# A change to a kernel

A Trainium2 kernel in Tile. Each change is traced through the code before it is run; then its result is given, and at the end why.

## The inputs

From the reference program:

~~~python
D_MODEL = 2048
BATCH = 1
SEQ = 256
DEPTH = 2
DEC_BATCH = 1
DEC_SEQ = 64
PAST_LEN = 256
CHUNK = 64
N_EVEN = (DEPTH + 1) // 2
N_ODD = DEPTH // 2
EPS = 1e-6
SSM_HEAD_DIM = 64
SSM_INNER = D_MODEL
SSM_HEADS = SSM_INNER // SSM_HEAD_DIM
SSM_GROUPS = 4
SSM_STATE = 128
SSM_CONV = 4
SSM_CONV_DIM = SSM_INNER + 2 * SSM_GROUPS * SSM_STATE
ATT_HEAD_DIM = 64
ATT_INNER = D_MODEL
ATT_HEADS = ATT_INNER // ATT_HEAD_DIM
ATT_KV_HEADS = 8
ATT_GROUP = ATT_HEADS // ATT_KV_HEADS
KV_DIM = ATT_KV_HEADS * ATT_HEAD_DIM
WINDOW = 128
CONV_WIDTH = 2 * D_MODEL
SHORT_CONV = 3
EVEN_PROJ = 2 * SSM_INNER + 2 * SSM_GROUPS * SSM_STATE + SSM_HEADS + 2 * ATT_INNER + 2 * KV_DIM
EVEN_MIX = SSM_INNER + ATT_INNER
kernel_name = "hybrid_ssd_swa_shortconv_stream_step"
_drawn_inputs = setup_inputs
def setup_inputs(seed: int = 0) -> dict:
    key = jax.random.key(seed)
    ks = jax.random.split(key, 32)
    def nrm(k, shape, s=1.0):
        return s * jax.random.normal(k, shape, jnp.float32)
    D = D_MODEL
    dt0 = jnp.exp(jax.random.uniform(ks[13], (N_EVEN, SSM_HEADS), jnp.float32, math.log(1e-3), math.log(1e-1)))
    return {
        'x_prompt': nrm(ks[0], (BATCH, SEQ, D)),
        'x_sample': nrm(ks[1], (DEC_BATCH, DEC_SEQ, D)),
        'c_prompt': nrm(ks[2], (BATCH, D)),
        'c_sample': nrm(ks[3], (DEC_BATCH, D)),
        'cache_k': nrm(ks[4], (N_EVEN, DEC_BATCH, WINDOW, ATT_KV_HEADS, ATT_HEAD_DIM)),
        'cache_v': nrm(ks[5], (N_EVEN, DEC_BATCH, WINDOW, ATT_KV_HEADS, ATT_HEAD_DIM)),
        'state_conv_a': nrm(ks[6], (N_EVEN, DEC_BATCH, SSM_CONV - 1, SSM_CONV_DIM)),
        'state_ssm': nrm(ks[7], (N_EVEN, DEC_BATCH, SSM_HEADS, SSM_HEAD_DIM, SSM_STATE), 0.1),
        'state_conv_c': nrm(ks[8], (N_ODD, DEC_BATCH, SHORT_CONV - 1, CONV_WIDTH)),
        'w_ada': nrm(ks[9], (DEPTH, D, 3 * D), D ** -0.5),
        'b_ada': nrm(ks[10], (DEPTH, 3 * D), 0.01),
        'norm_pre': 1.0 + nrm(ks[11], (DEPTH, D), 0.1),
        'norm_post': 1.0 + nrm(ks[12], (DEPTH, D), 0.1),
        'w_in_even': nrm(ks[14], (N_EVEN, D, EVEN_PROJ), D ** -0.5),
        'conv_a_w': nrm(ks[15], (N_EVEN, SSM_CONV, SSM_CONV_DIM), SSM_CONV ** -0.5),
        'conv_a_b': nrm(ks[16], (N_EVEN, SSM_CONV_DIM), 0.1),
        'dt_bias': dt0 + jnp.log(-jnp.expm1(-dt0)),
        'a_log': jnp.log(jax.random.uniform(ks[17], (N_EVEN, SSM_HEADS), jnp.float32, 1.0, 16.0)),
        'd_skip': 1.0 + nrm(ks[18], (N_EVEN, SSM_HEADS), 0.1),
        'norm_ssm': 1.0 + nrm(ks[19], (N_EVEN, SSM_INNER), 0.1),
        'sinks': nrm(ks[20], (N_EVEN, ATT_HEADS)),
        'w_out_even': nrm(ks[21], (N_EVEN, EVEN_MIX, D), EVEN_MIX ** -0.5),
        'w_in_odd': nrm(ks[22], (N_ODD, D, 4 * CONV_WIDTH), D ** -0.5),
        'conv_c_w': nrm(ks[23], (N_ODD, SHORT_CONV, CONV_WIDTH), SHORT_CONV ** -0.5),
        'w_out_odd': nrm(ks[24], (N_ODD, CONV_WIDTH, D), CONV_WIDTH ** -0.5),
    }
def setup_inputs(seed=0):
    import zlib
    import numpy as np
    out = dict(_drawn_inputs(seed))
    spreads = {}
    factors = {'sinks': 8.0}
    for name, (base, spread) in spreads.items():
        noise = np.random.default_rng([zlib.crc32(name.encode()), seed]).standard_normal(out[name].shape)
        drawn = base * np.exp(spread * noise) if base else spread * noise
        out[name] = __import__('jax').numpy.asarray(drawn.astype(out[name].dtype))
    for name, factor in factors.items():
        out[name] = (out[name] * factor).astype(out[name].dtype)
    return out
~~~

## The kernel

This version passes the check below. Parts that the changes do not touch are left out, as marked.

~~~python
from contextlib import ExitStack
import concourse.bass as bass
import concourse.tile as tile
from concourse import mybir
from concourse.masks import make_identity
from concourse._compat import with_exitstack
F32 = mybir.dt.float32
F32R = mybir.dt.float32r
I32 = mybir.dt.int32
AF = mybir.ActivationFunctionType
ALU = mybir.AluOpType
AX = mybir.AxisListType
PSUM = bass.MemoryType.PSUM
D = 2048
KT = D // 128
TP, TS = 256, 64
T = TP + TS
NH = 32
NEG = -1.0e30
EPS = 1e-6
LOOK = 2
# ... lines 22 to 43 stand in the diff
    psm = ctx.enter_context(tc.tile_pool(name="psm", bufs=3, space=PSUM))
    pss = ctx.enter_context(tc.tile_pool(name="pss", bufs=4, space=PSUM))
    psa = ctx.enter_context(tc.tile_pool(name="psa", bufs=1, space=PSUM))
    dram = ctx.enter_context(tc.tile_pool(name="dram", bufs=1, space=bass.MemoryType.DRAM))
    wk = ctx.enter_context(tc.tile_pool(name="wk", bufs=2))
    ev = ExitStack()
    sp = [ev.enter_context(tc.tile_pool(name="spe", bufs=SPE)), 512]
    def gtile(name, dt=F32):
        return act.tile([128, 4, T], dt, tag="G", name=name)
    def stile(shape, name):
        t = sp[0].tile([128, sp[1]], F32, tag="S", name=name)
        n = 1
        for d in shape[1:]:
            n *= d
        t = t[:, 0:n]
        if len(shape) == 3:
            t = t.rearrange("p (a b) -> p a b", a=shape[1])
        return t[0 : shape[0]]
    def mmps(name):
        return psm.tile([128, T], F32, tag="mm", name=name)
    def sps(shape, name):
        return pss.tile(shape, F32, tag="sm", name=name)
    def load(name, ap, pool=None, eng=None):
        t = (pool or const).tile(list(ap.shape), F32, name=name)
        (eng or nc.sync).dma_start(t, ap)
# ... lines 69 to 82 stand in the diff
    gpre = load("gpre", i["gpreT"], eng=G)
    gpost = load("gpost", i["gpostT"], eng=G)
# ... lines 85 to 90 stand in the diff
    G.affine_select(tri, ones, pattern=[[1, 128]], base=0, channel_multiplier=-1, compare_op=ALU.is_ge, fill=0.0)
    cs = const.tile([128, KT, 32], F32, name="cs")
    V.memset(cs, 0.0)
    S.activation(cs[:, :, 0:2], cT, AF.Silu)
    ep = ev.enter_context(tc.tile_pool(name="ep", bufs=1))
    fold = ep.tile([128, 64], F32, name="fold")
    V.tensor_tensor(fold, ident[:, 0:64], ident[:, 64:128], op=ALU.add)
    es = const.tile([128, 2, 32], F32, name="es")
    V.memset(es, 0.0)
    for s in range(2):
        V.memset(es[:, s, s : s + 1], 1.0)
    jobs, tasks, wait = [], [], [0]
    side = {"gen": None, "rate": 0.0, "due": 0.0}
    def tick():
        if side["gen"]:
            side["due"] += side["rate"]
            while side["due"] >= 1.0:
                side["due"] -= 1.0
                if next(side["gen"], None) is None:
                    side["gen"] = None
                    break
        if tasks:
            wait[0] -= 1
            if wait[0] <= 0:
                step()
    def step():
        w = next(tasks[0], None)
        if w is None:
            tasks.pop(0)
            w = 1
        wait[0] = w
    def run():
        for _ in jobs.pop(0)():
            tick()
    def flush():
        while jobs:
            run()
    def finish_tasks():
        while tasks:
            step()
    def finish_side():
# ... lines 132 to 152 stand in the diff
                    ps = get()
                    xh, xl = h[0][kt // 4][:, kt % 4, :], h[1][kt // 4][:, kt % 4, :]
                    PE.matmul(ps, lhsT=wh[:, n, :], rhs=xh, start=st, stop=False)
                    PE.matmul(ps, lhsT=wh[:, n, :], rhs=xl, start=False, stop=False)
                    PE.matmul(ps, lhsT=wl[:, n, :], rhs=xh, start=False, stop=en)
                    if then:
                        then(ps)
                    if m % 4 == 3:
                        yield
            jobs.append(mm)
            while len(jobs) > LOOK:
                run()
    def once(name, make=mmps):
        got = []
        def get():
            if not got:
                got.append(make(name))
            return got[0]
        return get
    def unit(src, name, h, then):
        get = once("p" + name)
        block(src, "w" + name, [(get, k, k == 0, k == 15, then if k == 15 else None) for k in range(16)], h)
    def pair(src, name, h, k0, then):
        en = []
        for n in range(2):
            get = once(f"p{name}{n}")
            en += [(get, k0 + k, k == 0, k == 7, then[n] if k == 7 else None) for k in range(8)]
        block(src, "w" + name, en, h)
    mod = [const.tile([128, 3, KT, 2], F32, name=f"mod{l}") for l in range(2)]
    ada_ps = {}
    def ada_pe(l, b, sub, make=None, end=True, raw=None):
        if sub == 0:
            ada_ps[b] = make(f"adap{b}")[:, 0:128] if make else psa.tile([128, 128], F32, tag="ada", name=f"adap{l}_{b}")
        ps = ada_ps[b]
        w = raw
        if raw is None:
            w = wp.tile([128, 4, 512], F32, tag="w", name=f"adaw{l}_{b}_{sub}")
            nc.sync.dma_start(w, i["wada"][l, b, sub])
        for k in range(4):
            kt = 4 * sub + k
            for q in range(4):
                PE.matmul(ps[32 * q : 32 * q + 32, :], lhsT=cs[:, kt, :],
                          rhs=(w[k] if raw else w[:, k, :])[:, 128 * q : 128 * q + 128],
# ... lines 196 to 209 stand in the diff
        acc = None
        for n, (l, b, kt) in enumerate(kts):
            fetch(n + AHEAD)
            w = raw.pop(n)
            if kt == 0:
                acc = [stile([128, 512], f"adac{l}_{b}_{s}") for s in range(2)]
            for s in range(2):
                c = cs[:, kt, s : s + 1]
                if kt == 0:
                    V.tensor_scalar(acc[s], w, c, None, op0=ALU.mult)
                else:
                    V.scalar_tensor_tensor(acc[s], w, c, acc[s], op0=ALU.mult, op1=ALU.add)
            if kt == 15:
                ps = psa.tile([128, 128], F32, tag="ada", name=f"adap{l}_{b}")
                for s in range(2):
# ... lines 225 to 235 stand in the diff
        else:
            PE.matmul(pt[:, 0:64], lhsT=row, rhs=fold, start=True, stop=True)
        got = pt.rearrange("p (q s) -> p q s", q=4)[:, :, 0:2]
        if one is not None:
            for m in range(2):
                V.tensor_scalar(mod[0][:, m, one, :], got[:, m, :], bada[:, 0, m, one : one + 1],
                                gpre[:, 0, one : one + 1] if m else 1.0, op0=ALU.add, op1=ALU.mult)
        elif b < 8:
            dst = mod[l][:, 0:2, 2 * b : 2 * b + 2, :]
            bia = bada[:, l, 0:2, 2 * b : 2 * b + 2]
            V.tensor_tensor(dst, got.rearrange("p (m t) s -> p m t s", m=2),
                            bia.unsqueeze(3).to_broadcast([128, 2, 2, 2]), op=ALU.add)
            V.tensor_tensor(dst[:, 1], dst[:, 1],
                            gpre[:, l, 2 * b : 2 * b + 2].unsqueeze(2).to_broadcast([128, 2, 2]),
                            op=ALU.mult)
        else:
            t0 = 4 * (b - 8)
            dst = mod[l][:, 2, t0 : t0 + 4, :]
            V.tensor_tensor(dst, got, bada[:, l, 2, t0 : t0 + 4].unsqueeze(2).to_broadcast([128, 4, 2]),
                            op=ALU.add)
            V.tensor_tensor(dst, dst, gpost[:, l, t0 : t0 + 4].unsqueeze(2).to_broadcast([128, 4, 2]),
                            op=ALU.mult)
    TB = ((0, 0, 128), (128, 0, 128), (192, 64, 64))
    def rstd(ps, n, name, table=False, base=None):
        v = wk.tile([128, 3], F32, tag="rv", name=name + "v")
        vh = wk.tile([128, 3], F32, tag="rh", name=name + "h")
        y = wk.tile([128, 3], F32, tag="ry", name=name + "y")
        t = wk.tile([128, 3], F32, tag="rt", name=name + "t")
        if base is None:
            V.tensor_scalar(v, ps, 1.0 / n, EPS, op0=ALU.mult, op1=ALU.add)
            V.tensor_scalar(vh, ps, -0.5 / n, -0.5 * EPS, op0=ALU.mult, op1=ALU.add)
        else:
            V.scalar_tensor_tensor(v, ps, 1.0 / n, base, op0=ALU.mult, op1=ALU.add)
            V.tensor_scalar(vh, v, -0.5, None, op0=ALU.mult)
        if table:
            S.activation(t, v, AF.Sqrt)
            V.reciprocal(y, t)
        else:
            V.tensor_scalar(t.bitcast(I32), v.bitcast(I32), 1, None, op0=ALU.logical_shift_right)
            V.tensor_scalar(y.bitcast(I32), t.bitcast(I32), -1.0, float(0x5F3759DF), op0=ALU.mult, op1=ALU.add)
        for _ in range(1 if table else 3):
            V.tensor_tensor(t, y, y, op=ALU.mult)
            V.tensor_tensor(t, t, vh, op=ALU.mult)
            V.scalar_tensor_tensor(y, t, 1.5, y, op0=ALU.add, op1=ALU.mult)
        dg = wk.tile([128, 3, 128], F32, tag="dg", name=name + "d", bufs=1)
        pb = sps([128, T], name + "b")
        for b, (t0, c0, n_) in enumerate(TB):
            V.tensor_scalar(dg[:, b, :], ident, y[:, b : b + 1], None, op0=ALU.mult)
            PE.matmul(pb[:, t0 + c0 : t0 + c0 + n_], lhsT=ones, rhs=dg[:, b, c0 : c0 + n_], start=True, stop=True)
        return pb
    def by_token(acc, name, one):
        ps = sps([128, 3], name)
        for b, (t0, _, _) in enumerate(TB):
            PE.matmul(ps[:, b : b + 1], lhsT=acc[:, t0 : t0 + 128], rhs=one, start=True, stop=True)
        return ps
    def mean(ps, n, name):
        b = wk.tile([128, 3], F32, tag="rb", name=name)
        V.tensor_scalar(b, ps, 1.0 / n, EPS, op0=ALU.mult, op1=ALU.add)
        return b
    def sumsq(acc, t, first, name):
        sq = stile([128, T], name)
        S.activation(sq, t, AF.Square)
        if first:
            V.tensor_copy(acc, sq)
        else:
            V.tensor_tensor(acc, acc, sq, op=ALU.add)
    def modulate(xt, rs, l, k0, nk, h):
        for kt in range(k0, k0 + nk):
            g, k = kt // 4, kt % 4
            if k == 0:
                h[0].append(gtile(f"hh{l}_{g}", F32R))
                h[1].append(gtile(f"hl{l}_{g}", F32R))
            t = stile([128, T], f"mt{l}_{kt}")
            for s, a, b in SEGS:
                sc, sh = mod[l][:, 1, kt, s : s + 1], mod[l][:, 0, kt, s : s + 1]
                hi = h[0][g][:, k, a:b]
                V.scalar_tensor_tensor(t[:, a:b], xt[g][:, k, a:b], sc, rs[:, a:b], op0=ALU.mult, op1=ALU.mult)
# ... lines 313 to 360 stand in the diff
                                         ("sinksT", "convaw", "convab", "dskipT", "normssm", "cprev"))
    dtb = ep.tile([64, 1], F32, name="dtb")
    alog = ep.tile([128, NH], F32, name="alog")
    def load_later():
        for p in range(4):
            G.dma_start(kT[p][:, 256:384], i["cachekT"][:, p, :])
        G.dma_start(vt[2], i["cachev"])
        G.memset(dtb, 0.0)
        G.dma_start(dtb[0:32], i["dtb"])
        for t, n in ((sinks, "sinksT"), (cw, "convaw"), (cb, "convab"), (dskip, "dskipT"), (nssm, "normssm"),
                     (cprev, "cprev")):
            G.dma_start(t, i[n])
        G.dma_start(alog, i["alog"].to_broadcast([128, NH]))
    nca = ep.tile([128, 24, 2, 3], F32, name="nca")
    h0 = ([], [])
# ... lines 376 to 401 stand in the diff
            a = dst = acc[g][:, u, :]
        elif g % 2 == 0:
            a = dst = qps[g // 2 - 1][:, :, u, :]
            ps = ps.rearrange("p (c t) -> p c t", c=5)
        else:
# ... lines 407 to 413 stand in the diff
                V.tensor_tensor(kT[u][:, d0 : d0 + s1 - s0], ps[:, s0:s1], a[:, s0:s1], op=ALU.add)
            gate = G.dma_start(o["nk"][:, u, 0, :], kT[u][:, 128:256])
            if u == 0:
                with tc.issue_after(gate.ins):
                    load_later()
            G.dma_start(o["nk"][:, u, 1, :], kT[u][:, 320:448])
            return
        if end and g == 1:
# ... lines 422 to 497 stand in the diff
    side["rate"] = RATE_A
    CH = (
        (0, 0, 64, 0, ((0, 64),)),
        (64, 0, 128, 0, ((0, 128),)),
        (128, 0, 192, 0, ((0, 128), (1, 64))),
        (192, 64, 192, 64, ((0, 128), (1, 128))),
        (256, 256, 192, 0, ((2, 128), (3, 64))),
    )
    STEPS = (((0, 0, 0), (1, 0, 64), (2, 1, 0)), ((3, 0, 0), (4, 1, 0)))
    yah, yal = [None] * 4, [None] * 4
    held, queued = [], [0, 1]
    def attention(p):
        qp, gp = qps.pop(p), gps.pop(p)
        S.activation(gp, gp, AF.Silu)
        ya = gtile(f"ya{p}")
        sk = sinks[:, p, :]
        def scores(st):
            ss = [[sps([128, 2, 256], f"s{p}_{st}{m}{h}") for h in range(2)] for m in range(2)]
            for c, m, c1 in STEPS[st]:
                q0, k0, nk, c0, vb = CH[c]
                for u in range(2):
                    for h in range(2):
                        PE.matmul(ss[m][h][:, u, c1 + c0 : c1 + c0 + nk],
                                  lhsT=qp[64 * h : 64 * h + 64, c, 2 * u : 2 * u + 2, :],
                                  rhs=kT[p][64 * h : 64 * h + 64, k0 : k0 + nk], start=True, stop=True)
            pr = [[stile([128, 2, 256], f"pr{p}_{st}{m}{h}") for h in range(2)] for m in range(2)]
            nc_ = len(STEPS[st])
            mx = wk.tile([128, 3, 4], F32, tag="mx", name=f"mx{p}_{st}")
            pe = wk.tile([128, 3, 4], F32, tag="es", name=f"es{p}_{st}")
            sm = wk.tile([128, 3, 4], F32, tag="sum", name=f"sum{p}_{st}")
            skb = sk.unsqueeze(1).to_broadcast([128, nc_, 4])
            for j, (c, m, c1) in enumerate(STEPS[st]):
                a = c1 + CH[c][3]
                for h in range(2):
                    V.tensor_reduce(mx[:, j, 2 * h : 2 * h + 2], ss[m][h][:, :, a : a + CH[c][2]], axis=AX.X, op=ALU.max)
# ... lines 533 to 535 left out
            V.tensor_tensor(pe, skb, mx, op=ALU.add)
            for j, (c, m, c1) in enumerate(STEPS[st]):
                a = c1 + CH[c][3]
                for u in range(4):
                    S.activation(pr[m][u // 2][:, u % 2, a : a + CH[c][2]], ss[m][u // 2][:, u % 2, a : a + CH[c][2]],
                                 AF.Exp, bias=mx[:, j, u : u + 1], scale=0.125, accum_out=sm[:, j, u : u + 1])
                if CH[c][3]:
                    for h in range(2):
                        G.memset(pr[m][h][:, :, c1:a], 0.0)
            S.activation(pe, pe, AF.Exp)
            V.tensor_tensor(sm, sm, pe, op=ALU.add)
            V.reciprocal(sm, sm)
            for j, (c, m, c1) in enumerate(STEPS[st]):
                a, nk = c1 + CH[c][3], CH[c][2]
                for h in range(2):
                    x = pr[m][h][:, :, a : a + nk]
                    V.tensor_tensor(x, x, sm[:, j, 2 * h : 2 * h + 2].unsqueeze(2).to_broadcast([128, 2, nk]),
                                    op=ALU.mult)
            return pr
        def turn(st, pr):
            pts = {}
            for c, m, c1 in STEPS[st]:
                for n, (_, kk) in enumerate(CH[c][4]):
                    pp = sps([128, 4, 128], f"pt{p}_{c}{n}")
                    for u in range(4):
                        PE.transpose(pp[0:kk, u, :], pr[m][u // 2][:, u % 2, c1 + 128 * n : c1 + 128 * n + kk], ident)
                    pt = stile([128, 4, 128], f"pts{p}_{c}{n}")
                    if (c + n) % 2 == 0:
                        S.activation(pt[0:kk], pp[0:kk], AF.Copy)
                    else:
                        V.tensor_copy(pt[0:kk], pp[0:kk])
                    pts[c, n] = pt
            return pts
        def values(st, pts):
            po = psa.tile([128, 2, 4, 64], F32, tag="ada", name=f"o{p}_{st}")
            po = [po[:, 0], po[:, 1]]
            if len(STEPS[st]) > 2:
                po.append(mmps(f"o{p}_{st}c")[:, 0:256].rearrange("p (u t) -> p u t", u=4))
            for j, (c, _, _) in enumerate(STEPS[st]):
# ... lines 575 to 606 left out
    for p in range(2, 4):
        qps[p] = act.tile([128, 5, 4, 64], F32, tag="G", name=f"q{p}")
        gps[p] = gtile(f"g{p}")
        for r in range(8):
            def then(ps, p=p, r=r):
                if r < 4:
                    S.activation(qps[p][:, :, r, :], ps.rearrange("p (c t) -> p c t", c=5), AF.Copy)
                else:
                    S.activation(gps[p][:, r - 4, :], ps, AF.Copy)
                if r == 7:
                    queued.append(p)
                    tasks.append(attention(p))
            unit(wie[8 * p - 16 + r], f"q{p}{r}", h0, then)
    BL = ((0, 128), (128, 128), (256, 64))
# ... lines 621 to 632 left out
    def time_steps(dtr):
# ... lines 634 to 636 left out
        for b, (t0, nt) in enumerate(BL):
# ... lines 638 to 641 left out
        s_ = stile([128, 3, NH], "sps")
        q_ = stile([128, 3, NH], "spq")
        S.activation(e_, dt, AF.Abs)
        S.activation(e_, e_, AF.Exp, scale=-1.0)
        V.tensor_scalar(s_, e_, 2.0, None, op0=ALU.add)
        V.reciprocal(s_, s_)
        V.tensor_tensor(s_, s_, e_, op=ALU.mult)
        V.tensor_tensor(q_, s_, s_, op=ALU.mult)
# ... lines 650 to 653 left out
        V.tensor_tensor(e_, e_, s_, op=ALU.mult)
        V.scalar_tensor_tensor(dt, dt, 0.0, e_, op0=ALU.max, op1=ALU.add)
# ... lines 656 to 671 left out
        for b, (t0, nt) in enumerate(BL):
            PE.matmul(atp[:, t0 : t0 + nt], lhsT=dta[0:nt, b, :], rhs=tri[0:nt, 0:nt], start=True, stop=True)
        at = stile([32, T], "acumT")
        V.tensor_copy(at, atp)
        G.dma_start(acs_t, at)
        for b, (t0, nt) in enumerate(BL):
            G.dma_start(acs_b[b, :, 0:nt], at[:, t0 : t0 + nt])
    def dt_unit(src, h, then):
        w = wp.tile([128, 16, 128], F32, tag="w", name="wdt")
        nc.sync.dma_start(w, src)
        get = once("pdt")
        for hf in range(2):
            wh = wp.tile([128, 8, 128], F32R, tag="wh", name=f"wdt{hf}")
# ... lines 685 to 687 left out
            def mm(hf=hf, wh=wh):
                ps = get()
                for n in range(8):
                    kt = 8 * hf + n
# ... lines 692 to 703 left out
    def conv(ci, dst):
        def then(ps):
            xp = stile([128, 326], f"xp{ci}")
            G.memset(xp[:, 0:3], 0.0)
            G.tensor_copy(xp[:, 259:262], cprev[:, ci, :])
            S.activation(xp[:, 3:259], ps[:, 0:256], AF.Copy)
            S.activation(xp[:, 262:326], ps[:, 256:320], AF.Copy)
            G.tensor_copy(nca[:, ci, 0, :], xp[:, 256:259])
            G.tensor_copy(nca[:, ci, 1, :], xp[:, 323:326])
            cv = stile([128, 323], f"cv{ci}")
            S.activation(cv, xp[:, 0:323], AF.Identity, scale=cw[:, ci, 0:1], bias=cb[:, ci : ci + 1])
            for n in range(1, 3):
                V.scalar_tensor_tensor(cv, xp[:, n : n + 323], cw[:, ci, n : n + 1], cv, op0=ALU.mult, op1=ALU.add)
            for d0, c0, n in ((0, 0, 256), (256, 259, 64)):
                V.scalar_tensor_tensor(dst[:, d0 : d0 + n], xp[:, c0 + 3 : c0 + 3 + n], cw[:, ci, 3:4],
                                       cv[:, c0 : c0 + n], op0=ALU.mult, op1=ALU.add)
        return then
    ysh, ysl = [None] * 4, [None] * 4
    def ssd(g):
# ... lines 723 to 726 left out
        def fetch(b):
            t0, nt = BL[b]
# ... lines 729 to 735 left out
        def decay(b):
            nt = BL[b][1]
# ... lines 738 to 741 left out
        def inputs(b):
            t0, nt = BL[b]
# ... lines 744 to 759 left out
        def mix(b):
            nt = BL[b][1]
# ... lines 762 to 764 left out
        def outputs(b):
            t0, nt = BL[b]
# ... lines 767 to 787 left out
        def states(b):
            nt = BL[b][1]
# ... lines 790 to 864 left out
    def group_xbc(g):
        bTs[g], cTs[g], xss[g] = stile([128, T], f"bT{g}"), stile([128, T], f"cT{g}"), gtile(f"xs{g}")
        for n in range(6):
            f = conv(16 + g, bTs[g]) if n == 0 else conv(20 + g, cTs[g]) if n == 1 else conv(4 * g + n - 2, xss[g][:, n - 2, :])
            def then(ps, f=f, n=n):
                f(ps)
                if n == 5:
                    tasks.append(ssd(g))
# ... lines 873 to 875 left out
    for n in range(KT):
        def then(ps, n=n):
            if n % 4 == 0:
                ot[n // 4] = gtile(f"o{n // 4}")
            S.activation(ot[n // 4][:, n % 4, :], ps, AF.Copy)
# ... lines 881 to 891 left out
        V.tensor_tensor(t, ps, t, op=ALU.add)
# ... lines 893 to 897 left out
    def add(n, ps):
        t = ot[n // 4][:, n % 4, :]
        V.tensor_tensor(t, ps, t, op=ALU.add)
# ... lines 901 to 923 left out
    def residual(l, xs, each, by):
# ... lines 925 to 930 left out
        sums = by_token(facc, f"rp{l}t", ones[:, 0:1])
# ... lines 932 to 946 left out
    live = {}
# ... lines 948 to 975 left out
    def wc_block(j):
        en = []
# ... lines 978 to 982 left out
    def square(n, t):
        sq = stile([128, T], f"x1q{n}")
        S.activation(sq, t, AF.Square)
        PE.matmul(pq, lhsT=ones, rhs=sq, start=n == 0, stop=n == KT - 1)
    def more(n=1):
        for _ in range(n):
# ... lines 989 to 993 left out
    row = stile([1, T], "x1row")
    V.tensor_copy(row, pq[0:1, :])
    sums = by_token(row, "r1t", ones[0:1, 0:1])
# ... lines 997 to 1004 left out
    for c in range(32):
# ... lines 1006 to 1018 left out
        if c == 15:
            for n in range(KT):
                def then(ps, n=n):
                    if n % 4 == 0:
                        ot[n // 4] = gtile(f"oo{n // 4}")
                    S.activation(ot[n // 4][:, n % 4, :], ps, AF.Copy)
# ... lines 1025 to 1037 left out
def _layout(a):
# ... lines 1039 to 1041 left out
    def units(w, cols):
# ... lines 1043 to 1051 left out
    tiles = [[2 * b, 2 * b + 1, 16 + 2 * b, 17 + 2 * b] for b in range(8)]
    tiles += [[32 + 4 * b + n for n in range(4)] for b in range(4)]
    w = a["w_ada"].reshape(2, 4, 4, 128, 48, 128)
    r["wada"] = c(w[:, :, :, :, tiles, :].transpose(0, 4, 1, 3, 2, 5, 6)).reshape(2, 12, 4, 128, 4, 512)
# ... lines 1056 to 1063 left out
    k0, v0, g0 = q0 + 2048, q0 + 2560, q0 + 3072
# ... lines 1065 to 1117 left out
def kernel(**inputs):
# ... lines 1119 to 1123 left out
    ins = {n: nc.dram_tensor(f"in_{n}", a.shape, F32, kind="ExternalInput").ap() for n, a in arrays.items()}
# ... lines 1125 to 1131 left out
    nk = r["nk"].transpose(2, 3, 1, 0).reshape(2, 1, 1, 128, 8, 64)
# ... lines 1133 to 1136 left out
    first, second = ([c(v[s]) for v in (nk, nv, nca, nssm, ncc)] for s in range(2))
    return (c(y[None, :TP]), c(y[None, TP:]), *first, *second)
~~~

## The check

Each version is built for the chip and then run in the instruction-level simulator with its race detector on. The run must end, and the outputs must be finite and agree with the reference within bounds. A version can fail by a data race, a semaphore race, a deadlock, NaN or inf, wrong values, a read of memory that it has not written, or a refusal by the build. The simulator fills memory that was never written with NaN and refuses most reads of bytes that still belong to an earlier tile. Tile gives a tile its slot at its first write; tiles of one tag take their slots in the order in which the code first writes them, while other ready work may be reordered; a deadlock over slots is found when the kernel is built. The race detector takes semaphore waits and drains, with what follows from them, as order. Queue order serves between TensorE's matmuls and transposes, except in the row-tile case below; on another engine it does not order a compute instruction's write after an earlier compute instruction's read, whatever the distance. It also counts as data races, when nothing orders them, two engines on one PSUM bank and 32-partition quadrant, reads included; two matmuls from different row tiles of one tiling mode into one bank and quadrant; and two Pool instructions in which different Q7 cores both read or both write the same 16 partitions, the cores being counted from each operand's start partition. A wait on an engine's compute instruction covers its earlier compute instructions. Most reads of SBUF or PSUM bytes last written under another tensor's name are refused, padding included.

## Change 1, to the kernel above

~~~diff
--- before.py
+++ after.py
@@ -22,22 +22,24 @@
 SPE = 19
 WAIT_S, WAIT_T = 6, 2
 AHEAD = 3
+WARM = 12
 RATE_0, RATE_A, RATE_B, RATE_C, RATE_D = 0.36, 0.55, 0.2, 0.6, 0.14
 SEGS = ((0, 0, TP), (1, TP, T))
 @with_exitstack
 def hybrid_stream_step(ctx: ExitStack, tc: tile.TileContext, i, o):
     nc = tc.nc
-    V, S, G = nc.vector, nc.scalar, nc.gpsimd
     pin = [False]
-    class PE:
-        @staticmethod
-        def matmul(*a, **k):
-            ins = nc.tensor.matmul(*a, **k)
-            return tc.keep_in_program_order(ins) if pin[0] else ins
-        @staticmethod
-        def transpose(*a, **k):
-            ins = nc.tensor.transpose(*a, **k)
-            return tc.keep_in_program_order(ins) if pin[0] else ins
+    class Engine:
+        def __init__(self, eng):
+            self.eng = eng
+        def __getattr__(self, name):
+            f = getattr(self.eng, name)
+            def call(*a, **k):
+                ins = f(*a, **k)
+                return tc.keep_in_program_order(ins) if pin[0] else ins
+            return call
+    V, S, PE, SP = Engine(nc.vector), Engine(nc.scalar), Engine(nc.tensor), Engine(nc.sync)
+    G = nc.gpsimd
     const = ctx.enter_context(tc.tile_pool(name="const", bufs=1))
     wp = ctx.enter_context(tc.tile_pool(name="wp", bufs=3))
     act = ctx.enter_context(tc.tile_pool(name="act", bufs=21))
@@ -69,14 +71,14 @@
         return t
     cT = load("cT", i["cT"])
     xin = [gtile(f"x{g}") for g in range(4)]
-    for g in range(4):
-        nc.sync.dma_start(xin[g], i["xT"][:, 4 * g : 4 * g + 4, :])
+    for k0, nk in ((0, 4), (4, 4), (8, 4), (12, 2), (14, 2)):
+        nc.sync.dma_start(xin[k0 // 4][:, k0 % 4 : k0 % 4 + nk, :], i["xT"][:, k0 : k0 + nk, :])
     w0 = [act.tile([128, 4, 256], F32, tag="G", name=f"w0_{n}") for n in range(8)]
     for n in range(4):
         nc.sync.dma_start(w0[n], i["wada0"][n])
     early = [wp.tile([128, 16, 128], F32, tag="w", name=f"early{n}") for n in range(2)]
-    for n in range(2):
-        nc.sync.dma_start(early[n][:, 0:8, :], i["ws1"][0][n])
+    for n, k0, nk in ((0, 0, 4), (0, 4, 4), (1, 0, 8)):
+        nc.sync.dma_start(early[n][:, k0 : k0 + nk, :], i["ws1"][0][n][:, k0 : k0 + nk, :])
     for n in range(4, 8):
         nc.sync.dma_start(w0[n], i["wada0"][n])
     bada = load("bada", i["badaT"], eng=G)
@@ -85,6 +87,9 @@
     V.tensor_scalar(bada[:, :, 1, :], bada[:, :, 1, :], 1.0, None, op0=ALU.add)
     ident = const.tile([128, 128], F32, name="ident")
     make_identity(nc, ident)
+    pick = const.tile([128, 5], F32, name="pick")
+    V.memset(pick, 0.0)
+    V.memset(pick[:, 2:3], 1.0)
     ones = const.tile([128, 128], F32, name="ones")
     V.memset(ones, 1.0)
     tri = const.tile([128, 128], F32, name="tri")
@@ -132,21 +137,29 @@
         while side["gen"] and next(side["gen"], None) is not None:
             pass
         side["gen"] = None
-    def split(dst_h, dst_l, src, parts=1):
+    def split(dst_h, dst_l, src, then=None):
         S.activation(dst_h, src, AF.Copy)
-        n = src.shape[1] // parts
-        for m in range(0, src.shape[1], n):
-            V.tensor_tensor(dst_l[:, m : m + n], src[:, m : m + n], dst_h[:, m : m + n].bitcast(F32), op=ALU.subtract)
-    def block(src, name, entries, h, pool=wp, order=None, parts=1):
+        if then:
+            then[0]()
+        V.tensor_tensor(dst_l, src, dst_h.bitcast(F32), op=ALU.subtract)
+        if then:
+            then[1]()
+    def block(src, name, entries, h, pool=wp, order=None, between=None):
         if early:
             w = early.pop(0)
         else:
             w = pool.tile([128, 16 if pool is wp else 8, 128], F32, tag="w" if pool is wp else "G", name=name)
-            nc.sync.dma_start(w[:, 0 : len(entries), :], src)
+            for m, one in enumerate(src if isinstance(src, list) else [src]):
+                n = one.shape[1]
+                SP.dma_start(w[:, n * m : n * m + n, :], one)
         for hf in range(len(entries) // 8):
             wh = wp.tile([128, 8, 128], F32R, tag="wh", name=f"{name}h{hf}")
             wl = wp.tile([128, 8, 128], F32R, tag="wl", name=f"{name}l{hf}")
-            split(wh, wl, w[:, 8 * hf : 8 * hf + 8, :], parts)
+            if between:
+                for m in (0, 4):
+                    split(wh[:, m : m + 4, :], wl[:, m : m + 4, :], w[:, m : m + 4, :], None if m else between)
+            else:
+                split(wh, wl, w[:, 8 * hf : 8 * hf + 8, :])
             def mm(wh=wh, wl=wl, part=entries[8 * hf : 8 * hf + 8]):
                 for m, n in enumerate(order or range(8)):
                     get, kt, st, en, then = part[n]
@@ -196,14 +209,14 @@
                           start=kt == 0, stop=kt == 15)
         if sub == 3 and end:
             ada_end(l, b, ps)
-    def ada_side(blocks):
+    def ada_side(blocks, end=None):
         kts = [(l, b, kt) for l, b in blocks for kt in range(16)]
         raw = {}
         def fetch(n):
             if n < len(kts):
                 l, b, kt = kts[n]
                 raw[n] = stile([128, 512], f"adas{l}_{b}_{kt}")
-                nc.sync.dma_start(raw[n], i["wada"][l, b, kt // 4, :, kt % 4, :])
+                SP.dma_start(raw[n], i["wada"][l, b, kt // 4, :, kt % 4, :])
         for n in range(AHEAD):
             fetch(n)
         yield 1
@@ -225,11 +238,15 @@
                     for q in range(4):
                         PE.matmul(ps[32 * q : 32 * q + 32, :], lhsT=es[:, s, :],
                                   rhs=acc[s][:, 128 * q : 128 * q + 128], start=s == 0, stop=s == 1)
-                ada_end(l, b, ps)
+                (end or ada_end)(l, b, ps)
             yield 1
     def ada_end(l, b, ps, one=None):
+        ada_turn(l, b, ada_row(l, b, ps, one), one)
+    def ada_row(l, b, ps, one=None):
         row = wk.tile([128, 128], F32, tag="arow", name=f"adar{l}_{b}_{one}")
         S.activation(row, ps, AF.Copy)
+        return row
+    def ada_turn(l, b, row, one=None):
         pt = sps([128, 128], f"adat{l}_{b}_{one}")
         if one is None:
             PE.transpose(pt, row, ident)
@@ -313,48 +330,81 @@
                 S.activation(hi, t[:, a:b], AF.Identity, bias=sh)
                 V.scalar_tensor_tensor(h[1][g][:, k, a:b], t[:, a:b], sh, hi.bitcast(F32),
                                        op0=ALU.add, op1=ALU.subtract)
+    pin[0] = True
     S.activation(wk.tile([128, 1], F32, tag="rt", name="table"), cs[:, 0, 0:1], AF.Sqrt, scale=0.0)
     sums = [stile([128, T], f"ss{n}") for n in range(2)]
-    for k in range(KT):
-        sumsq(sums[k % 2], xin[k // 4][:, k % 4, :], k < 2, f"ss0_{k}")
+    warm = mmps("warm")
+    for n in range(WARM):
+        PE.matmul(warm[:, 0:128], lhsT=ones, rhs=xin[0][:, n % 4, 0:128], start=True, stop=True)
+    def xsq(kt, eng):
+        x = xin[kt // 4][:, kt % 4, :]
+        sq = stile([128, T], f"sq{kt}")
+        if eng is S:
+            S.activation(sq, x, AF.Square)
+        else:
+            V.tensor_tensor(sq, x, x, op=ALU.mult)
+        return sq
+    prev = None
+    for kt in range(12):
+        sq = xsq(kt, S)
+        if kt == 1:
+            V.tensor_tensor(sums[0], prev, sq, op=ALU.add)
+        elif kt:
+            V.tensor_tensor(sums[0], sums[0], sq, op=ALU.add)
+        prev = sq
+    sq12, sq14, sq13 = xsq(12, S), xsq(14, S), xsq(13, V)
+    V.tensor_tensor(sums[1], sq13, sq14, op=ALU.add)
+    V.tensor_tensor(sums[1], sums[1], xsq(15, S), op=ALU.add)
+    ss = sps([128, 3], "ss0t")
+    def tokens(sq, first=False, last=False):
+        for b, (t0, _, _) in enumerate(TB):
+            PE.matmul(ss, lhsT=sq[:, t0 : t0 + 128], rhs=pick[:, 2 - b : 5 - b],
+                      start=first and b == 0, stop=last and b == 2)
     def ada_first(t, ks, ps):
         for kt in ks:
             for q in range(2):
                 c = 64 * (kt % 2) + 32 * q
                 PE.matmul(ps[c : c + 32, :], lhsT=cs[:, kt, :],
                           rhs=w0[4 * t + kt // 4][:, kt % 4, 128 * q : 128 * q + 128], start=kt < 2, stop=kt > 13)
-    pin[0] = True
     ps0 = psa.tile([128, 128], F32, tag="ada", name="adaf0")
+    tokens(sums[0], first=True)
+    tokens(sq12)
     ada_first(0, range(4), ps0)
-    base = mean(by_token(sums[0], "ss0a", ones[:, 0:1]), D, "r0m")
-    ss = by_token(sums[1], "ss0t", ones[:, 0:1])
-    ada_first(0, range(4, 16), ps0)
-    rsp = rstd(ss, D, "r0", True, base)
-    ada_end(0, 0, ps0, 0)
+    tokens(sums[1], last=True)
+    ada_first(0, range(4, 8), ps0)
+    rsp = rstd(ss, D, "r0", True)
+    ada_first(0, range(8, 16), ps0)
     rsb = stile([128, T], "rsb")
     def normal(kt, rs):
         x = xin[kt // 4][:, kt % 4, :]
         V.tensor_tensor(x, x, rs, op=ALU.mult)
-    def shifted(kt, h, late=True):
+    def parts(kt):
         g, k = kt // 4, kt % 4
-        if k == 0:
-            h[0].append(gtile(f"hh0_{g}", F32R))
-            h[1].append(gtile(f"hl0_{g}", F32R))
+        if len(h0[0]) == g:
+            h0[0].append(gtile(f"hh0_{g}", F32R))
+            h0[1].append(gtile(f"hl0_{g}", F32R))
+        return [(xin[g][:, k, a:b], h0[0][g][:, k, a:b], h0[1][g][:, k, a:b],
+                 mod[0][:, 1, kt, s : s + 1], mod[0][:, 0, kt, s : s + 1], slice(a, b)) for s, a, b in SEGS]
+    def rounded(kt):
+        for x, hi, lo, sc, sh, _ in parts(kt):
+            S.activation(hi, x, AF.Identity, scale=sc, bias=sh)
+    def shifted(kt):
         t = stile([128, T], f"mt0_{kt}")
-        last = []
-        for s, a, b in SEGS:
-            sc, sh = mod[0][:, 1, kt, s : s + 1], mod[0][:, 0, kt, s : s + 1]
-            x, hi, lo = xin[g][:, k, a:b], h[0][g][:, k, a:b], h[1][g][:, k, a:b]
-            last.append((x, hi, lo, sc, sh, t[:, a:b]))
-            ih = S.activation(hi, x, AF.Identity, scale=sc, bias=sh)
-        for x, hi, lo, sc, sh, ts in last:
-            if late:
-                S.activation(ts, hi.bitcast(F32), AF.Identity, scale=-1.0, bias=sh)
-                il = V.scalar_tensor_tensor(lo, x, sc, ts, op0=ALU.mult, op1=ALU.add)
-            else:
-                V.tensor_scalar(ts, x, sc, sh, op0=ALU.mult, op1=ALU.add)
-                il = V.tensor_tensor(lo, ts, hi.bitcast(F32), op=ALU.subtract)
-        return ih, il
+        rounded(kt)
+        for x, hi, lo, sc, sh, c in parts(kt):
+            S.activation(t[:, c], hi.bitcast(F32), AF.Identity, scale=-1.0, bias=sh)
+        return t
+    def rest(kt, t):
+        for x, hi, lo, sc, sh, c in parts(kt):
+            V.scalar_tensor_tensor(lo, x, sc, t[:, c], op0=ALU.mult, op1=ALU.add)
+    def direct(kt):
+        t = stile([128, T], f"mt0_{kt}")
+        for x, hi, lo, sc, sh, c in parts(kt):
+            V.tensor_scalar(t[:, c], x, sc, sh, op0=ALU.mult, op1=ALU.add)
+        return t
+    def direct_rest(kt, t):
+        for x, hi, lo, sc, sh, c in parts(kt):
+            V.tensor_tensor(lo, t[:, c], hi.bitcast(F32), op=ALU.subtract)
     kT = [stile([128, 448], f"kT{p}") for p in range(4)]
     vt = [stile([128 if n < 3 else 64, 512], f"vt{n}") for n in range(4)]
     sinks, cw, cb, dskip, nssm, cprev = (ep.tile(list(i[n].shape), F32, name=n) for n in
@@ -376,26 +426,37 @@
     acc = [gtile(f"acc{g}") for g in range(2)]
     qps = {p: act.tile([128, 5, 4, 64], F32, tag="G", name=f"q{p}") for p in range(2)}
     gps = {p: gtile(f"g{p}") for p in range(2)}
-    PIECES = ((0, 1), (1, 1), (2, 2), (4, 4), (8, 4), (12, 4))
-    PAIRS = ((), (3, 10), (1, 6, 11, 16), (1, 6, 11, 16), (2, 9), ())
-    DEPTH = (2, 4, 4, 3, 3, 0)
     first = [(0, b, sub) for b in range(1, 7) for sub in range(4)]
-    fetched, begun, carried = [], set(), {}
+    fetched, begun = [], set()
     def ada_fetch(depth):
         while first and len(fetched) < depth:
             q = first.pop(0)
             t = [act.tile([128, 2, 512], F32, tag="G", name=f"adaw{q[1]}_{q[2]}{m}") for m in range(2)]
             for m in range(2):
-                nc.sync.dma_start(t[m], i["wada"][q[0], q[1], q[2]][:, 2 * m : 2 * m + 2, :])
+                SP.dma_start(t[m], i["wada"][q[0], q[1], q[2]][:, 2 * m : 2 * m + 2, :])
             fetched.append((q, [t[k // 2][:, k % 2, :] for k in range(4)]))
-    def ada_pair(depth):
+    todo = []
+    def lag(n, f, *a):
+        todo.append([n, f, a])
+    def known(kts, step, turn=None):
+        got = {}
+        if turn:
+            lag(step, *turn)
+        lag(2 * step, lambda: got.update({kts[0]: shifted(kts[0])}))
+        lag(3 * step, lambda: got.update({kts[1]: shifted(kts[1])}))
+        lag(3 * step, lambda: rest(kts[0], got[kts[0]]))
+        lag(4 * step, lambda: rest(kts[1], got[kts[1]]))
+    def ada_pair(depth, step):
         for _ in range(2):
-            q, raw = fetched.pop(0)
-            ada_pe(*q, raw=raw)
+            (l, b, sub), raw = fetched.pop(0)
+            ada_pe(l, b, sub, raw=raw, end=False)
         ada_fetch(depth)
-        if q[2] == 3:
-            for kt in (2 * q[1], 2 * q[1] + 1):
-                shifted(kt, h0)
+        kts = (2 * b, 2 * b + 1)
+        if sub == 3:
+            known(kts, step, (ada_turn, l, b, ada_row(l, b, ada_ps[b])))
+        else:
+            for n, kt in enumerate(kts):
+                lag((n + 1) * step, normal, kt, rsb)
     def start_unit(n, ps, end):
         g, u = n // 4, n % 4
         if g < 2:
@@ -407,7 +468,10 @@
             a = dst = gps[g // 2 - 1][:, u, :]
         if n not in begun:
             begun.add(n)
-            S.activation(a, ps, AF.Copy)
+            if n < 16 and n % 3 == 2:
+                V.tensor_copy(a, ps)
+            else:
+                S.activation(a, ps, AF.Copy)
             return
         if end and g == 0:
             for s0, s1, d0 in ((0, 256, 0), (256, 320, 384)):
@@ -422,76 +486,89 @@
             dst = stile([128, T], f"vT{u}")
         V.tensor_tensor(dst, ps, a, op=ALU.add)
         if end and g == 1:
-            for m, t0, nt in ((0, 0, 128), (1, 128, 128), (3, 256, 64)):
-                pt = sps([128, 128], f"vp{u}_{m}")
-                PE.transpose(pt[0:nt, :], dst[:, t0 : t0 + nt], ident)
-                S.activation(vt[m][:, 128 * u : 128 * u + 128], pt[0:nt, :], AF.Copy)
-    normal(0, rsp)
-    behind = shifted(0, h0, False)
-    normal(1, rsp)
-    S.activation(rsb, rsp, AF.Copy)
-    banks = [0]
+            def turn(u=u, dst=dst):
+                for m, t0, nt in ((0, 0, 128), (1, 128, 128), (3, 256, 64)):
+                    pt = sps([128, 128], f"vp{u}_{m}")
+                    PE.transpose(pt[0:nt, :], dst[:, t0 : t0 + nt], ident)
+                    S.activation(vt[m][:, 128 * u : 128 * u + 128], pt[0:nt, :], AF.Copy)
+            lag(1, turn)
+    banks, seen = [0], [0]
     def bank(name):
         banks[0] += 1
         return mmps(name) if banks[0] % 5 < 3 else sps([128, T], name)
-    for j, (k0, nk) in enumerate(PIECES):
-        nxt = PIECES[j + 1] if j + 1 < len(PIECES) else None
-        pairs, seen = list(PAIRS[j]), [0]
-        if j:
-            ada_fetch(DEPTH[j])
-        def then(n, ps, j=j, nxt=nxt, pairs=pairs, seen=seen):
-            c = seen[0]
-            seen[0] += 1
-            if not (j == 0 and n >= 20):
-                start_unit(n, ps, j == len(PIECES) - 1)
-            if j == 0 and c == 10:
-                ps1 = psa.tile([128, 128], F32, tag="ada", name="adaf1")
-                ada_first(1, range(16), ps1)
-                ada_end(0, 0, ps1, 1)
-                shifted(1, h0, False)
-                ada_fetch(DEPTH[1])
-            if c == 2 and nxt and j > 1:
-                for kt in range(nxt[0], nxt[0] + nxt[1]):
-                    normal(kt, rsb)
-            if c == 13 and j == 0:
-                for kt in (2, 3):
-                    normal(kt, rsb)
-            if pairs and c >= pairs[0]:
-                pairs.pop(0)
-                ada_pair(DEPTH[j])
-            if j == 2 and c == 8:
-                side["gen"], side["rate"] = ada_side([(0, 7)]), RATE_0
-            if j == 4 and c == 16:
-                finish_side()
-                for kt in (14, 15):
-                    shifted(kt, h0)
-        src = i["ws1"][k0] if nk == 1 else i["ws2"] if nk == 2 else i["ws4"][k0 // 4 - 1]
-        nu = 8 if nk == 1 else 16 // nk
-        order = [nk * u + k for k in range(nk) for u in range(8 // nk)]
-        groups = list(range(24 // nu))
-        if j == 1:
-            groups, order = [2, 0, 1], None
-        for g in groups:
-            en = []
-            for u in range(nu):
-                n = nu * g + u
-                keep = n >= 20 and j < 2
-                if keep and j:
-                    get = carried[n]
-                else:
-                    get = once(f"s{j}_{n}", bank)
-                    carried[n] = get
-                en += [(get, k0 + k, k == 0 and not (keep and j), k == nk - 1 and not (keep and j == 0),
-                        (lambda ps, n=n, f=then: f(n, ps)) if k == nk - 1 else None) for k in range(nk)]
-            with ExitStack() as behind_:
-                if j == 0 and g:
-                    for q in behind:
-                        behind_.enter_context(tc.issue_after(q.ins))
-                block(src[g], f"ws{j}{g}", en, h0, wp, [4, 5, 6, 7, 0, 1, 2, 3] if j == 1 and g == 2 else order,
-                      2 if j == 0 and g == 0 else 1)
-            if j == 0 and g == 0:
-                ada_fetch(DEPTH[0])
+    def then(n, ps, end, plan):
+        start_unit(n, ps, end)
+        seen[0] += 1
+        now = [t for t in todo if t[0] <= 1]
+        for t in todo:
+            t[0] -= 1
+        todo[:] = [t for t in todo if t[0] > 0]
+        for _, f, a in now:
+            f(*a)
+        for f in plan.get(seen[0], ()):
+            f()
+    def products(src, name, units, kts, plan, end=False, **how):
+        by_kt = isinstance(src, list)
+        get = {n: once(f"s{name}_{n}", bank) for n in units}
+        en = [(get[n], k, k == kts[0], k == kts[-1],
+               (lambda ps, n=n: then(n, ps, end, plan)) if k == kts[-1] else None)
+              for n, k in ([(n, k) for k in kts for n in units] if by_kt else [(n, k) for n in units for k in kts])]
+        block(src, "ws" + name, en, h0, wp, **how)
+    row0 = ada_row(0, 0, ps0, 0)
+    normal(0, rsp)
+    ada_turn(0, 0, row0, 0)
+    t0 = direct(0)
+    tile1 = {}
+    def later_first(ks):
+        if 0 in ks:
+            tile1["ps"] = psa.tile([128, 128], F32, tag="ada", name="adaf1")
+        ada_first(1, ks, tile1["ps"])
+        if 15 in ks:
+            row = ada_row(0, 0, tile1["ps"], 1)
+            lag(1, ada_turn, 0, 0, row, 1)
+            lag(2, lambda: tile1.update(t=direct(1)))
+            lag(2, rounded, 1)
+            lag(4, lambda: direct_rest(1, tile1["t"]))
+    plan = {1: [lambda: S.activation(rsb, rsp, AF.Copy)], 2: [lambda: normal(1, rsb)],
+            6: [lambda: later_first(range(8))], 10: [lambda: later_first(range(8, 16))],
+            24: [lambda: ada_pair(2, 2)], 32: [lambda: ada_pair(4, 2)]}
+    w1 = i["ws1"]
+    products(w1[0][0], "a0", range(8), [0], plan,
+             between=(lambda: rounded(0), lambda: direct_rest(0, t0)))
+    products(w1[0][1], "a1", range(8, 16), [0], plan)
+    products([w1[k][2][:, 0:4, :] for k in range(2)], "b0", range(16, 20), [0, 1], plan)
+    products([w1[k][2][:, 4:8, :] for k in range(2)], "b1", range(20, 24), [0, 1], plan, order=[0, 4, 1, 5, 2, 6, 3, 7])
+    ada_fetch(2)
+    products(w1[1][0], "c0", range(8), [1], plan)
+    ada_fetch(4)
+    products(w1[1][1], "c1", range(8, 16), [1], plan)
+    def side_end(l, b, ps):
+        row = ada_row(l, b, ps)
+        lag(1, ada_turn, l, b, row)
+    def side7():
+        side["gen"], side["rate"] = ada_side([(0, 7)], side_end), RATE_0
+    def end7():
+        finish_side()
+        for n, kt in enumerate((14, 15)):
+            lag(n, normal, kt, rsb)
+        known((14, 15), 1)
+    for k0, nk, at, lead in ((2, 2, (3, 8, 13, 18), 4), (4, 4, (2, 7, 12, 17), 3), (8, 4, (4, 12), 3), (12, 4, (), 0)):
+        base = 40 + 24 * (0, 1, 2, 3)[(2, 4, 8, 12).index(k0)]
+        plan = {base + c: [lambda lead=lead: ada_pair(lead, 1)] for c in at}
+        if k0 == 2:
+            plan[base + 12] = [side7]
+        if k0 == 8:
+            plan[base + 17] = [end7]
+        nu = 16 // nk
+        src = i["ws2"] if nk == 2 else i["ws4"][k0 // 4 - 1]
+        for g in range(24 // nu):
+            products(src[g], f"{k0}_{g}", range(nu * g, nu * g + nu), list(range(k0, k0 + nk)), plan, k0 == 12,
+                     order=[nk * u + k for k in range(nk) for u in range(8 // nk)])
+            if g == 0:
+                ada_fetch(lead)
     flush()
+    while todo:
+        todo.pop(0)[1]()
     pin[0] = False
     side["gen"] = ada_side([(0, b) for b in range(8, 12)] + [(1, b) for b in range(5)])
     later = [(1, b, sub) for b in range(5, 8) for sub in range(4)]
~~~

### Trace

1. Hunks in diff order.
 - `WARM`; the `Engine` wrapper lets `keep_in_program_order` reach V, S, PE and SP while `pin[0]` holds. G stays raw.
 - xT and early loads are split. `pick` [128,5] is new in const.
 - `split` and `block` gain `then`/`between` and list sources.
 - `ada_side` gains `end`; `ada_end` is cut into `ada_row` (psa to wk "arow") and `ada_turn` (sps to mod).
 - The opening norm: warm matmuls in an "mm" bank, square tiles in tag "S", `ss` accumulated through `pick`, and `ada_first` in three runs.
 - `shifted` is cut into `rounded`, `shifted`, `rest`, `direct` and `direct_rest`.
 - The schedule becomes `todo`/`lag`, `plan` and `products`. The v transposes are deferred.

2. Wrapper. `xsq(kt, S)` tests `eng is S`, the same object, so identity holds. `gate = G.dma_start` still comes from the raw engine, so `gate.ins` is unchanged. How the builder treats pinned DMAs is not printed. If every pinned instruction is emitted in code order on its engine, a slot wait also holds back the later code of that engine; it is safe if slots suffice in code order.

3. `pick`. Column 2 is 1, the rest 0, and both memsets precede use. b=0 takes `pick[:, 2:5]` = [1,0,0]; b=1 takes `1:4` = [0,1,0]; b=2 takes `0:3` = [0,0,1]. Each matmul writes all three columns of `ss`. Only the first has start, only the last stop; the Trainium skill's PSUM page says a first matmul clears its bank's bits and later ones add. `ada_first` between them writes `ps0`, another bank.

4. Are all sixteen squares counted? The loop gives `sums[0]` = 0 to 11: kt 1 writes it from `prev` and `sq`, later trips add. `sq12` goes alone. `sums[1]` = 13+14, then +15. `rstd(ss, D, "r0", True)` takes the `base is None` branch, which adds EPS once. The value agrees with the old split mean.

5. Warm tile. Twelve matmuls read `ones` and `xin[0]` columns 0:128, both written. Nobody reads `warm`, so its slot frees after its own writes.

6. `ada_first` runs 0-3, 4-7, 8-15 keep `start=kt < 2`, `stop=kt > 13`; each kt parity owns its two quadrants, and K is 128, so there are no separate row tiles. psa has one slot: `row0 = ada_row(0, 0, ps0, 0)` stands before `adaf1`, whose first write is at seen 6.

7. First products. a0 pops `early[0]`; `between` splits 0:4, runs `rounded(0)`, subtracts, runs `direct_rest(0, t0)`, then splits 4:8. `parts(0)` appends the h tiles inside `direct(0)`. `normal(0, rsp)` and `ada_turn` stand before. With LOOK = 2, a0's `mm` runs only after b0's block, so every read of h kt 0 follows its write in code.

8. kt 1, by hand. Seen 1 copies `rsb`; seen 2 is `normal(1)`; seen 6 and 10 run `later_first`. At 10, lag 1 gives `ada_turn` at 11, lag 2 gives `direct(1)` and `rounded(1)` at 12, lag 4 gives `direct_rest` at 14. b0, the first reader of kt 1, begins after seen 16. That closes by the count.

9. b0 list source. `n = one.shape[1]` = 4, so kt 0 fills w 0:4 and kt 1 fills 4:8; the entries iterate k outside n, the same order. Four banks open: numbers 17 to 20 are mm, sps, sps, mm, within 3 and 4 slots. b1's order finishes one unit at a time.

10. kt 2 and 3. Pairs at 24 and 32 with step 2: normals at 26 and 28, `ada_turn` at 34, `shifted(2)` 36, `shifted(3)` and `rest(2)` 38, `rest(3)` 40. Seen reaches 40 exactly at the end of c1, and the next job begins at 41. It closes with no spare unit. Later phases: k0=2 pairs 13 and 18 finish at +22; k0=4 pair 17 at +21; k0=8 pair 12 at +16; all below 24. Pairs total 2+4+4+2 = 12, the 24 entries of `first`.

11. Last block. `end7` at seen 105 ends the side generator; `side_end` queues `ada_turn` ahead of the normals. At 106 run `ada_turn`, `normal(14)`, `normal(15)`; then 107 to 109. k0=12 begins at 113. If the side generator ended itself by a tick, its turn was queued earlier still. Its psa tile comes after pair 12 (seen 100) closed b=6.

12. Could tag "G" (21) overflow under full pinning? At seen 48 after the refill: four fetched entries take 8 slots, acc/qps/gps 6, hh0_0 and hl0_0 2, xin 4: 20. hh0_1 and hl0_1 would make 22, and V stuck there in order could block the pair at 53. However, xin[0]'s last printed read is `rest(3)` at seen 40, so xin takes 3 and the sum is 21. In k0=4, `lead` is 3: xin 2, h 6, 6, 6 = 20. Earlier, w0's eight tiles are all read by seen 10, before `ada_fetch(2)`. It fits, exactly at the peak.

13. Tag "S" (19): rsb, up to six side tiles and two or three mt tiles; at the end kT 4, vt 4 and a vT. wh/wl: the fourth block's split follows a0's `mm`. sm: at most two unit banks plus a turn; the three vp tiles are copied out in turn. No cycle shows.

14. `todo.pop(0)[1]()` would drop arguments, but the last lagged entry, unit 7's `turn`, runs at the next unit, so the list is empty. `then` is redefined at function level only after `flush()`.

15. `start_unit`: V copies PSUM to SBUF in fp32 for n = 2, 5, 8, 11, 14, legal. Units 16-23 get kt 0+1 at once, 0-15 get kt 1 from c0/c1; every kt 0..15 is counted once.

16. Forecast. No fault stands. The riskiest place is the G peak of 21 under in-order V, S and SP, closed by `rest(3)` at seen 40 freeing xin[0]; a deadlock through unseen builder behaviour is the remaining risk. The version is expected to pass.

Verdict before the run: it passes the check (chance of passing: 77 in 100).

### Result

The version passed the check. It also gave the right result on a Trainium2 chip.

## Why change 1 passed

A near version deadlocked:

~~~text
DeadlockException: Deadlock detected!
Tile adaw6_11_1546 (needed by I-1548, InstDMACopy from kernel.py::38) is waiting for a slot of tag 'G' of pool 'act' (bufs=21); all of that tag's slots are held by acc0_288, acc1_289, adaw5_20_1404, adaw5_21_1405, adaw5_30_1408, adaw5_31_1409, adaw6_00_1541, adaw6_01_1542, adaw6_10_1545, g0_292, g1_293, hh0_0_302, hh0_1_941, hh0_2_1453, hl0_0_303, hl0_1_942, hl0_2_1454, q0_290, q1_291, x2_85, x3_86.
If the tiles on a line above must be live at the same time, raise bufs= for their tag or give some of them another tag.
  line 1203, in kernel: with tile.TileContext(nc) as tc:
~~~

From that version to this one:

~~~diff
--- before.py
+++ after.py
@@ -553,5 +553,5 @@
             lag(n, normal, kt, rsb)
         known((14, 15), 1)
-    for k0, nk, at, lead in ((2, 2, (3, 8, 13, 18), 4), (4, 4, (2, 7, 12, 17), 4), (8, 4, (4, 12), 3), (12, 4, (), 0)):
+    for k0, nk, at, lead in ((2, 2, (3, 8, 13, 18), 4), (4, 4, (2, 7, 12, 17), 3), (8, 4, (4, 12), 3), (12, 4, (), 0)):
         base = 40 + 24 * (0, 1, 2, 3)[(2, 4, 8, 12).index(k0)]
         plan = {base + c: [lambda lead=lead: ada_pair(lead, 1)] for c in at}
~~~

The easiest place to break is pool `act`, tag "G", with `bufs=21`. In the `k0 == 4` phase, the second pair ends ada block 4, and `shifted(8)` then first writes hh0_2 and `rest(8)` hl0_2, both before the third pair. Live there are acc, q and g (6), six h tiles, and x2 and x3: 14 in all. Each fetched entry takes two slots. The `3` in `(4, 4, (2, 7, 12, 17), 3)` caps the third pair's refill at 6 slots, 20 in all.

With 4, that refill needs 8, or 22. The message shows it: 14 such tiles plus seven adaw tiles hold all 21, and adaw6_11 waits.

The adaw5_2 tiles are freed only by the fourth pair, after the phase's 17th unit, which is unit 16. Likely cycle, since the message names only slots: the stalled DMA on pinned SP holds back the weight load of units 16 to 19, the next one in code. Unit 16's matmuls need those weights and stand before that pair on pinned TensorE.

The deciding rule, that a tag has `bufs` slots and a tile waits while all of them are held, comes from the code and the message. The removed code had the same cap: `DEPTH = (2, 4, 4, 3, 3, 0)` gives 3 for piece `(4, 4)`.

The trace in hindsight. Step 12 decided it: "k0=4, lead is 3: xin 2, h 6, 6, 6 = 20" recounts correctly, and lead 4 would give the message's 22. Its other peak also holds: in the `k0 == 2` phase 8 + 6 + 4 + 3 = 21.

Step 14 is false in "runs at the next unit": `then` calls `start_unit` first, which adds `lag(1, turn)`, and collects entries with `t[0] <= 1` afterwards, so the turn runs in the same call. The list still empties.

Step 11 gave "Its psa tile comes after pair 12" without a count; about 42 ticks at 0.36 give 15 steps, and kt 15 needs the 17th, so it holds. By the same count 48 ticks, 17 steps, come before seen 105, so the alternative that step 11 names is what happens: the side block's `ada_turn` runs at 105, not at 106. The pass settles the doubt of steps 2 and 16 about pinned order for this version.

To carry over. When a change pins engines to program order and prefetches into a shared tag, add up the tag's live tiles at each refill of each phase, counting the tiles first written just before it, and compare with `bufs`.
